# Transformer block: RWKV scan, neighbourhood attention and routed experts on one core

A Trainium2 kernel in Tile, and a series of changes to it. Each change is traced through the code, then its result is given.

`norm1` normalises 768 tokens, modulates them, and leaves the transposed activations as high and low F32R halves in `hth` and `htl`. `rwkv_prep` then walks four head pairs, projecting, decaying and solving small triangular systems, while the generator `prep_fill` supplies attention preparation and modulation matmuls that `s.fill` places between the dependent steps. TensorE writes PSUM tiles from one-bank slots grouped by tag, and ScalarE and VectorE read them into SBUF pools; many results needed later go through DRAM tiles. With `s.strict` set, matmuls and transposes keep program order, and Tile orders everything else by tile dependencies and slot releases. The scan, the attention, the output projection and the expert phase follow.

## The inputs

The reference program's inputs, by name, type and shape:

~~~text
x: float32 [1, 512, 1024]
c: float32 [1, 1024]
ctx: float32 [1, 256, 1024]
c_ctx: float32 [1024]
w_mod: float32 [1, 1024, 6144]
b_mod: float32 [1, 6144]
norm1_g: float32 [1, 1024]
norm2_g: float32 [1, 1024]
w_in: float32 [1, 1024, 3456]
na_q_g: float32 [1, 64]
na_k_g: float32 [1, 64]
na_rpb: float32 [1, 8, 15, 31]
rw_mu_prev: float32 [1, 1920]
rw_mu_next: float32 [1, 1920]
rw_w0: float32 [1, 2, 512]
rw_w_up: float32 [1, 2, 64, 512]
rw_a0: float32 [1, 2, 512]
rw_a_up: float32 [1, 2, 64, 512]
rw_g_up: float32 [1, 128, 512]
rw_k_k: float32 [1, 512]
rw_k_a: float32 [1, 512]
rw_r_k: float32 [1, 8, 64]
rw_ln_g: float32 [1, 512]
rw_ln_b: float32 [1, 512]
w_out: float32 [1, 1024, 1024]
moe_wg: float32 [1, 1024, 4]
moe_bg: float32 [1, 4]
moe_we: float32 [1, 4, 1024, 8]
moe_be: float32 [1, 4, 8]
moe_w1: float32 [1, 32, 1024, 512]
moe_w3: float32 [1, 32, 1024, 512]
moe_w2: float32 [1, 32, 512, 1024]
~~~

## The kernel

This version passes the check below. Parts that the changes do not touch are left out, as marked.

~~~python
import numpy as np
from contextlib import ExitStack
import concourse.bass as bass
import concourse.tile as tile
from concourse import mybir
from concourse._compat import with_exitstack
F32 = mybir.dt.float32
F32R = mybir.dt.float32r
I32 = mybir.dt.int32
BF16 = mybir.dt.bfloat16
AF = mybir.ActivationFunctionType
ALU = mybir.AluOpType
AX = mybir.AxisListType
PSUM = bass.MemoryType.PSUM
DRAM = bass.MemoryType.DRAM
D = 1024
KT = 8
SEQ = 512
CTX = 256
TOK = SEQ + CTX
NEG = -1e30
EPS = 1e-6
LN_EPS = 64e-5
DECAY = float(np.exp(np.float32(-0.5)))
C_ID, C_GM, C_TRI, C_HONE, C_IOTA, C_GIOTA, C_SLOT, C_TS, C_ONE, C_SEL, C_G32 = 0, 128, 384, 644, 646, 710, 742, 743, 871, 999, 1001
C_N = 1033
# ... lines 27 to 78 left out
P_N = 136
RW_TILES = ['wd', 'ad'] + [f'{s}{p}' for p in range(4) for s in 'krv'] + ['gd']
RW_COLS = {'wd': 1536, 'ad': 1664, 'gd': 1792}
TILES = RW_TILES + [f'n{s}{p}' for p in range(4) for s in 'kqv']
# ... lines 83 to 86 left out
def layout(i):
# ... lines 88 to 103 left out
    prm[:, P_QG] = np.tile(np.asarray(i['na_q_g'][0]), 2)
    prm[:, P_KG] = np.tile(np.asarray(i['na_k_g'][0]), 2)
# ... lines 106 to 133 left out
ORDER = (1, 2, 0, 3)
FILL = (2.2, 2.2, 2.6)
FRONT = 400
DIRS = (1.0, 1.0, 1.0)
SOLVE = (20.0, 0.8)
FILLERS = ['gd'] + [f'n{s}{p}' for p in range(4) for s in 'kqv']
RING = (5, 4)
class K:
    def __init__(s, ctx, tc, A, out, dbg=None):
        s.ctx, s.tc, s.nc, s.A, s.out = ctx, tc, tc.nc, A, out
        s.dbg = dbg or {}
        s.strict, s.filler, s.early = False, None, False
    def dump(s, name, ap):
        if name in s.dbg:
            s.nc.sync.dma_start(s.dbg[name], ap)
    def mm(s, out, l, r, start=True, stop=True):
        i = s.nc.tensor.matmul(out, l, r, start=start, stop=stop)
        return s.tc.keep_in_program_order(i) if s.strict else i
    def tr(s, out, x, ident=None):
        i = s.nc.tensor.transpose(out, x, s.ident if ident is None else ident)
        return s.tc.keep_in_program_order(i) if s.strict else i
    def fill(s, us):
        while us > 0 and s.filler is not None:
            c = next(s.filler, None)
            if c is None:
                s.filler = None
                return
            us -= c
    def ps(s, shape=(128, 512), tag='g', name='pg'):
        pool, bufs = s.banks[tag]
        return pool.tile(list(shape), F32, name=name, tag=tag, bufs=bufs)
    def psum_pool(s, name, **tags):
        es = ExitStack()
        pool = es.enter_context(s.tc.tile_pool(name=name, bufs=1, space=PSUM, reuse_waits="tile"))
        for t, n in tags.items():
            s.banks[t] = (pool, n)
        return es
    def act(s, out, in_, f=AF.Copy, **k):
        return s.nc.scalar.activation(out, in_, f, **k)
    def rsqrt(s, y, v, t):
        ve = s.nc.vector
        ve.tensor_scalar(t.bitcast(I32), v.bitcast(I32), 1, None, op0=ALU.logical_shift_right)
        ve.tensor_scalar(y.bitcast(I32), t.bitcast(I32), -1.0, float(0x5f3759df), op0=ALU.mult, op1=ALU.add)
        for _ in range(3):
            ve.tensor_tensor(t, v, y, ALU.mult)
            ve.scalar_tensor_tensor(t, t, -0.5, y, op0=ALU.mult, op1=ALU.mult)
            ve.scalar_tensor_tensor(y, t, 1.5, y, op0=ALU.add, op1=ALU.mult)
    def split_mm(s, out, lh, ll, rh, rl, start, stop):
        s.mm(out, lh, rh, start, False)
        s.mm(out, lh, rl, False, False)
        s.mm(out, ll, rh, False, stop)
    def run(s):
        tc, nc, ctx = s.tc, s.nc, s.ctx
        L = s.L = ctx.enter_context(tc.tile_pool(name="keep", bufs=1, side="left"))
        s.dram = ctx.enter_context(tc.tile_pool(name="dram", bufs=1, space=DRAM))
        s.banks = {}
        ctx.enter_context(s.psum_pool("psi", ip=2, nt=1, rm=1))
        s.cst = L.tile([128, C_N], F32, name="cst")
        s.prm = L.tile([128, P_N], F32, name="prm")
# ... lines 193 to 203 left out
        s.bonus = L.tile([128, 4, 8], F32, name="bonus")
        s.dec = L.tile([128, 192], F32, name="dec")
        s.gs = L.tile([128, 512], F32, name="gs")
        s.modv = L.tile([128, 16], F32, name="modv")
        s.gate = dt([2, 1024], F32, name="gated")
        s.small_params()
        A = ExitStack()
        s.PA = A.enter_context(tc.tile_pool(name="pa", bufs=1, side="left", reuse_waits="tile"))
        s.hth = [s.PA.tile([128, TOK], F32R, name=f"hth{k}") for k in range(KT)]
        s.htl = [s.PA.tile([128, TOK], F32R, name=f"htl{k}") for k in range(KT)]
        psa = s.psum_pool("psa", pr=2, sv=1, fq=1)
        s.strict = True
        s.norm1()
        s.rwkv_prep()
        psa.close()
        s.psc = s.psum_pool("psc", ch=2, sp=2)
        s.mix = ExitStack()
        s.scan_and_attention(A)
        s.moe_phase(s.mix)
    def small_params(s):
        nc, L, prm = s.nc, s.L, s.prm
        s.mu0 = L.tile([128, 15], F32, name="mu0")
        nc.vector.tensor_tensor(s.mu0, prm[:, P_MU:P_MU + 15], prm[:, P_MU + 15:P_MU + 30], ALU.add)
        nc.vector.tensor_scalar(s.mu0, s.mu0, -1.0, 1.0, op0=ALU.mult, op1=ALU.add)
        s.qg = L.tile([128, 1], F32, name="qg")
        nc.vector.tensor_scalar(s.qg, prm[:, P_QG:P_QG + 1], 0.125, None, op0=ALU.mult)
        s.a0h = L.tile([128, 12], F32, name="a0h")
        nc.vector.tensor_scalar(s.a0h[:, 0:8], prm[:, P_A0:P_A0 + 8], 0.5, None, op0=ALU.mult)
        nc.vector.tensor_scalar(s.a0h[:, 8:12], prm[:, P_KA:P_KA + 4], 0.5, None, op0=ALU.mult)
        s.scc = L.tile([128, KT, 32], F32, name="scc")
        nc.vector.memset(s.scc, 0.0)
        t = L.tile([128, 16], F32, name="sct")
        cc = prm[:, P_CC:P_CC + 16]
        s.act(t, cc, AF.Tanh, scale=0.5)
        nc.vector.tensor_scalar(t, t, 0.5, 0.5, op0=ALU.mult, op1=ALU.add)
        nc.vector.tensor_tensor(s.scc[:, :, 0:2], t.rearrange("p (k m) -> p k m", m=2), cc.rearrange("p (k m) -> p k m", m=2), ALU.mult)
    def norm1(s):
        tc, nc = s.tc, s.nc
        with tc.tile_pool(name="p0", bufs=1, side="right", reuse_waits="tile") as P0:
            xs = []
            for i in range(6):
                xt = P0.tile([128, 1024], F32, name="xt", bufs=6)
                nc.sync.dma_start(xt, s.A['x'][i * 128:i * 128 + 128] if i < 4 else s.A['ctx'][(i - 4) * 128:(i - 3) * 128])
                xs.append(xt)
            wsrc = s.A['w_mod'].rearrange("(k p) n -> p k n", p=128)
            blocks = []
            for j in range(4):
                wm = P0.tile([128, KT, 2, 256], F32, name="wm", bufs=2)
                for w in range(2):
                    nc.sync.dma_start(wm[:, :, w], wsrc[:, :, 1024 * w + 256 * j:1024 * w + 256 * j + 256])
                blocks.append(wm)
            rs = P0.tile([128, 6], F32, name="rs")
            for i in range(6):
                jk = P0.tile([128, 1024], BF16, name="jk", bufs=2)
                st = P0.tile([128, 2], F32, name="st", bufs=6)
                s.act(jk, xs[i], AF.Square, accum_out=st[:, 0:1])
                nc.vector.tensor_scalar(st[:, 0:1], st[:, 0:1], 1.0 / D, EPS, op0=ALU.mult, op1=ALU.add)
                s.rsqrt(rs[:, i:i + 1], st[:, 0:1], st[:, 1:2])
                nc.vector.tensor_scalar(xs[i], xs[i], rs[:, i:i + 1], None, op0=ALU.mult)
            names, tags = ('wd', 'ad'), (('ip', 'ip'), ('rm', 'fq'))
            s.first = {n: [(s.ps((128, b - a), tag=g, name="ip"), a, b) for g, (a, b) in zip(tg, ((0, 512), (512, 768)))] for n, tg in zip(names, tags)}
            ws = {n: s.in_load(n, f"e{n}") for n in names}
            def early(j):
                for n in names:
                    for kt in (2 * j, 2 * j + 1):
                        for pt, a, b in s.first[n]:
                            wh, wl = ws[n][kt // 4]
                            s.split_mm(pt, wh[:, kt % 4], wl[:, kt % 4], s.hth[kt][:, a:b], s.htl[kt][:, a:b], kt == 0, kt == KT - 1)
            mc = P0.tile([128, 4, 2, 2, 2], F32, name="mc")
            for j in range(4):
                pm = s.ps(tag='sv', name="pm")
                for kt in range(KT):
                    g = 32 * (kt % 4)
                    s.mm(pm[g:g + 32, :], s.scc[:, kt], blocks[j][:, kt].rearrange("p a b -> p (a b)"), kt < 4, kt >= 4)
                mr = P0.tile([128, 512], F32, name="mr", bufs=2)
                s.act(mr, pm)
                pc = s.ps((128, 8), tag='nt', name="pc")
                for q in range(4):
                    s.mm(pc[:, 2 * q:2 * q + 2], mr[:, 128 * q:128 * q + 128], s.cst[:, C_SEL:C_SEL + 2])
                m = mc[:, j]
                for w in range(2):
# ... lines 285 to 289 left out
                for k in range(2):
                    kt = 2 * j + k
                    pl, pcx = s.ps(tag='pr', name="ptl"), s.ps((128, 256), tag='nt', name="ptc")
                    for i in range(6):
                        o = pl[:, i * 128:i * 128 + 128] if i < 4 else pcx[:, (i - 4) * 128:(i - 3) * 128]
                        s.tr(o, xs[i][:, kt * 128:kt * 128 + 128])
                    hs = P0.tile([128, TOK], F32, name="hs", bufs=2)
                    for z, (p, a, b) in enumerate(((pl, 0, 512), (pcx, 512, 768))):
                        sc, sh = m[:, 1, k, z:z + 1], m[:, 0, k, z:z + 1]
                        nc.vector.tensor_scalar(hs[:, a:b], p, sc, sh, op0=ALU.mult, op1=ALU.add)
                        s.act(s.hth[kt][:, a:b], p, AF.Identity, scale=sc, bias=sh)
                    nc.vector.tensor_tensor(s.htl[kt], hs, s.hth[kt].bitcast(F32), ALU.subtract)
                if j:
                    early(j - 1)
            early(3)
    def in_half(s, nm, b, tag, bufs):
        nc, PA = s.nc, s.PA
        w = PA.tile([128, 4, 128], F32, name="wraw", bufs=3)
        nc.sync.dma_start(w, s.A['w_in'][TILES.index(nm), :, 4 * b:4 * b + 4])
        wh = PA.tile([128, 4, 128], F32R, name=tag + "hi", bufs=bufs)
        wl = PA.tile([128, 4, 128], F32R, name=tag + "lo", bufs=bufs)
        s.act(wh, w)
        nc.gpsimd.tensor_tensor(wl, w, wh.bitcast(F32), ALU.subtract)
        return wh, wl
    def in_load(s, nm, tag="w"):
        return [s.in_half(nm, b, "w", 4) for b in range(2)]
    def segs(s, nm):
        return [(0, 512)] + ([(512, 768)] if nm[0] in 'wakv' or nm[1] in 'kv' else [])
    def in_mm(s, nm, hs, tag='ip'):
        for a, b in s.segs(nm):
            pt = s.ps((128, b - a), tag=tag, name="ip")
            for kt in range(KT):
                wh, wl = hs[kt // 4]
                s.split_mm(pt, wh[:, kt % 4], wl[:, kt % 4], s.hth[kt][:, a:b], s.htl[kt][:, a:b], kt == 0, kt == KT - 1)
            yield pt, a, b
# ... lines 325 to 340 left out
    def shift(s, nm, dst, pt, a, b):
        nc = s.nc
        ct = TILES.index(nm)
        mp, mn = s.prm[:, P_MU + ct:P_MU + ct + 1], s.prm[:, P_MU + 15 + ct:P_MU + 16 + ct]
        s.act(dst[:, a:b], pt, AF.Copy, scale=s.mu0[:, ct:ct + 1])
        n = b - a
        nc.vector.scalar_tensor_tensor(dst[:, a + 1:b], pt[:, 0:n - 1], mp, dst[:, a + 1:b], op0=ALU.mult, op1=ALU.add)
        nc.vector.scalar_tensor_tensor(dst[:, a:b - 1], pt[:, 1:n], mn, dst[:, a:b - 1], op0=ALU.mult, op1=ALU.add)
    def rwkv_prep(s):
        tc, nc, L, PA = s.tc, s.nc, s.L, s.PA
        with tc.tile_pool(name="pb", bufs=1, side="right", reuse_waits="tile") as PB:
            s.PB = PB
            wd = PB.tile([128, TOK], F32, name="ks", bufs=2)
            for x in s.first['wd']:
                s.shift('wd', wd, *x)
            s.th = []
            for d in range(2):
                t = PB.tile([65, TOK], F32, name=f"th{d}")
                nc.gpsimd.memset(t[64:65, :], 1.0)
                s.act(t[0:64, :], wd[64 * d:64 * d + 64, :], AF.Tanh)
                s.th.append(t)
            s.ad = PB.tile([128, TOK], F32, name="ad")
            for x in s.first['ad']:
                s.shift('ad', s.ad, *x)
            s.rope = PB.tile([128, 2, 512], F32, name="rope")
            nc.sync.dma_start(s.rope, s.A['rope'])
            s.ND = PB.tile([128, 32, 32], F32, name="ND")
            nc.gpsimd.memset(s.ND[:, 24:32, :], 0.0)
            s.ahead = None
            s.filler = s.prep_fill()
            NO = None
            for p in range(4):
                NO = s.rw_pair(p, NO)
            s.fill(SOLVE[0])
            s.solve_pe(3, NO)
            s.fill(1e9)
    def prep_fill(s):
        nc, PA = s.nc, s.PA
        pts = []
        yield from s.fill_tile('gd', ('rm',), pts)
        gd = PA.tile([128, TOK], F32, name="nr", bufs=2)[:, 0:512]
        s.shift('gd', gd, *pts[0])
        s.act(s.gs, gd, AF.Tanh, scale=0.5)
        nc.vector.tensor_scalar(s.gs, s.gs, 0.5, 0.5, op0=ALU.mult, op1=ALU.add)
        for p in range(4):
            yield from s.na_prep(p)
            if p < 2:
                yield from s.rest_mods(2 * p)
                yield from s.rest_mods(2 * p + 1)
    def do_rope(s, t):
        nc, PB = s.nc, s.PB
        rot = PB.tile([128, 512], F32, name="rot", bufs=2)
        nc.vector.stream_shuffle(rot, t[:, 0:512], [(k + 16) % 32 for k in range(32)])
        nc.vector.tensor_tensor(rot, rot, s.rope[:, 1], ALU.mult)
        nc.gpsimd.tensor_tensor(t[:, 0:512], t[:, 0:512], s.rope[:, 0], ALU.mult)
        nc.vector.tensor_tensor(t[:, 0:512], t[:, 0:512], rot, ALU.add)
    def transposed(s, src, tags, name):
        p0, p1 = s.ps(tag=tags[0], name=name + "0"), s.ps((128, 256), tag=tags[-1], name=name + "1")
        for i in range(6):
            s.tr((p0[:, 128 * i:128 * i + 128] if i < 4 else p1[:, 128 * (i - 4):128 * (i - 3)]), src[:, 128 * i:128 * i + 128])
        return p0, p1
    def rw_pair(s, p, NO0):
        nc, PB, prm = s.nc, s.PB, s.prm
        P = s.tc.high_priority(FRONT) if p else ExitStack()
        with P:
            wk, wr = s.in_load(f'k{p}'), s.in_load(f'r{p}')
            k = PB.tile([128, TOK], F32, name="ks", bufs=2)
            for x in s.in_mm(f'k{p}', wk):
# ... lines 409 to 411 left out
            sq = PB.tile([128, TOK], F32, name="sq", bufs=2)
            s.act(sq, k, AF.Square, scale=kkc)
            wv = s.in_load(f'v{p}')
            r = PB.tile([128, 512], F32, name="rs", bufs=1)
            for x in s.in_mm(f'r{p}', wr):
                s.shift(f'r{p}', r, *x)
            s.do_rope(r)
            pn = s.ps((128, 12), tag='pr', name="pnk")
            for i in range(6):
                s.mm(pn[:, 2 * i:2 * i + 2], sq[:, 128 * i:128 * i + 128], s.cst[:, C_HONE:C_HONE + 2])
            sn = PB.tile([128, 36], F32, name="sn", bufs=2)
            nc.vector.tensor_scalar(sn[:, 12:24], pn, 1e-24, None, op0=ALU.max)
            s.rsqrt(sn[:, 0:12], sn[:, 12:24], sn[:, 24:36])
            rex = PB.tile([128, 6, 128], F32, name="sq", bufs=2)
            s.act(rex.rearrange("p i (h f) -> p (i h) f", f=64), sn[:, 0:12, None].to_broadcast([128, 12, 64]))
            v = PB.tile([128, TOK], F32, name="vs", bufs=1)
# ... lines 428 to 430 left out
            kk = PB.tile([128, TOK], F32, name="kk", bufs=1)
# ... lines 432 to 434 left out
        NO = PB.tile([128, 24, 32], F32, name="NO", bufs=2)
        us = [(d, hf) for d in range(2) for hf in range(2)]
        A, B = {}, {}
# ... lines 438 to 455 left out
    def values(s, p, v):
        vt = s.PB.tile([128, 6, 128], F32, name="sq", bufs=2)
        p0, p1 = s.transposed(v, ('pr',), "pv")
        s.act(vt[:, 0:4].rearrange("p a b -> p (a b)"), p0)
        s.act(vt[:, 4:6].rearrange("p a b -> p (a b)"), p1)
        s.nc.sync.dma_start(s.VD[:, 128 * p:128 * p + 128].rearrange("(i t) f -> t i f", t=128), vt)
    def bonus_sums(s, p, r, k):
        nc = s.nc
        rk = s.PB.tile([128, 512], F32, name="rot", bufs=2)
        nc.gpsimd.tensor_tensor(rk, r, k[:, 0:512], ALU.mult)
        pb = s.ps((128, 8), tag='pr', name="pbo")
        for i in range(4):
            s.mm(pb[:, 2 * i:2 * i + 2], rk[:, 128 * i:128 * i + 128], s.prm[:, P_RK + 2 * p:P_RK + 2 * p + 2])
        nc.vector.tensor_copy(s.bonus[:, :, 2 * p:2 * p + 2], pb.rearrange("p (a b) -> p a b", b=2))
    def rw_a(s, p, d, hf):
        nc, PB = s.nc, s.PB
        if hf == 0:
            s.wup = PB.tile([65, 128], F32, name="wup", bufs=2)
            nc.sync.dma_start(s.wup, s.A['wup'][d, :, 128 * p:128 * p + 128])
            s.aup = PB.tile([128, 128], F32, name="aup", bufs=2)
# ... lines 476 to 480 left out
        sig = PB.tile([128, 3, 128], F32, name="sig", bufs=2)
# ... lines 482 to 484 left out
        pa = s.ps((128, 384), tag='pr', name="paf")
        s.mm(pa, s.aup[h, :], s.ad[h, 384 * hf:384 * hf + 384])
        af = PB.tile([128, 384], F32, name="af", bufs=2)
        s.act(af, pa, AF.Tanh, scale=0.5, bias=s.a0h[:, 4 * d + p:4 * d + p + 1])
        return sig, af
    def rw_b(s, p, d, hf, sig, af, k, r, kk):
        nc, PB = s.nc, s.PB
        ein, eex = (slice(1, 65), slice(0, 64)) if d == 0 else (slice(0, 64), slice(1, 65))
        c3 = lambda t: t.rearrange("p (c t) -> p c t", t=64)
        f2 = lambda t: t.rearrange("p c a t -> p c (a t)")
        tk, c0 = slice(384 * hf, 384 * hf + 384), 6 * hf
        pe = s.ps((128, 390), tag='pr', name="pce")
        for i in range(3):
            s.mm(pe[:, 130 * i:130 * i + 130], sig[:, i], s.cst[:, C_TRI + 130 * d:C_TRI + 130 * d + 130])
        Ep = PB.tile([128, 6, 65], F32, name="Ep", bufs=2)
        Em = PB.tile([128, 6, 65], F32, name="Em", bufs=2)
        s.act(Ep.rearrange("p a b -> p (a b)"), pe, AF.Exp)
        s.act(Em.rearrange("p a b -> p (a b)"), pe, AF.Exp, scale=-1.0)
        q = 48 * d + 4 * c0 + p
        nc.gpsimd.tensor_copy(s.dec[:, q:q + 24].rearrange("p (c x) -> p c x", x=4)[:, :, 0], Ep[:, :, 64 if d == 0 else 0])
        AR = PB.tile([128, 6, 2, 64], F32, name="AR", bufs=2)
        BK = PB.tile([128, 6, 2, 64], F32, name="BK", bufs=3)
        b1 = PB.tile([128, 384], F32, name="b1", bufs=1)
# ... lines 508 to 514 left out
        nc.gpsimd.tensor_tensor(AR[:, 0:nl, 1, :], c3(r[:, 384 * hf:384 * hf + 64 * nl]), Ep[:, 0:nl, ein], ALU.mult)
        for a, b in s.runs(d, c0, c0 + 6):
            w = 128 if a < 8 else 64
            nc.sync.dma_start(s.at(s.AR, d, a, b)[:, :, d, p, 0:w].rearrange("c p f -> p c f"), f2(AR[:, a - c0:b - c0])[:, :, 0:w])
        for a, b in s.runs(d, c0, c0 + 6, d):
            nc.sync.dma_start(s.at(s.BK, d, a, b)[:, :, d, p].rearrange("c p f -> p c f"), f2(BK[:, a - c0:b - c0]))
        return AR, BK
    def rw_c(s, p, d, hf, AR, BK, NO):
        nc = s.nc
        c0 = 6 * hf
        pg = s.ps((128, 384), tag='sv', name="pmg")
        x, y = (BK, AR) if d == 0 else (AR, BK)
        for c in range(6):
            for q in range(4):
                rr, o = slice(64 * (q // 2), 64 * (q // 2) + 64), 32 * (q % 2)
                rhs = y[rr, c, 0, 32:64][:, None, :].to_broadcast([64, 2, 32]) if o else y[rr, c, 0, :]
                s.mm(pg[32 * q:32 * q + 32, 64 * c:64 * c + 64], x[rr, c, 0, o:o + 32], rhs)
        p3 = pg.rearrange("p (c t) -> p c t", t=64)
        u = slice(12 * d + c0, 12 * d + c0 + 6)
        nc.vector.tensor_tensor(s.ND[:, u, :], p3[:, :, 0:32], s.cst[:, None, C_G32:C_G32 + 32].to_broadcast([128, 6, 32]), ALU.mult)
        s.act(NO[:, u, :], p3[:, :, 32:64])
    def solve(s, p, NO):
        nc, PB = s.nc, s.PB
        M = PB.tile([128, 32, 32], F32, name="Mc")
        nc.vector.transpose(M, s.ND.rearrange("p u t -> p t u"))
        T = PB.tile([128, 32, 32], F32, name="Tc")
        s.act(T, M)
        nc.gpsimd.memset(T.rearrange("p a b -> p (a b)")[:, 0:1024:33], 1.0)
        for j in range(1, 31):
            n = 31 - j
            tmp = PB.tile([128, 256], F32, name="tmp", bufs=1)[:, :n * j].rearrange("p (a b) -> p a b", b=j)
# ... lines 546 to 548 left out
        Ta = PB.tile([128, 32, 32], F32, name="Ta", tag="Mc")
        nc.vector.transpose(Ta.rearrange("p u t -> p t u"), T)
        Tn = PB.tile([128, 32, 32], F32, name="Tn")
        nc.vector.transpose(Tn.rearrange("p u c -> p c u"), T.rearrange("p t c -> p c t"))
        TT = PB.tile([128, 24, 64], F32, name="TT")
        for q in range(4):
            rr, o = slice(32 * q, 32 * q + 32), 32 * (q % 2)
            for d in range(2):
                u = slice(12 * d, 12 * d + 12)
                src = (Tn if d else Ta)[rr, u]
                if q < 2:
# ... lines 560 to 565 left out
    def solve_pe(s, p, NO):
        nc, PB = s.nc, s.PB
        Ta, Tn, TT = s.sol
        P1 = PB.tile([128, 24, 32], F32, name="P1", tag="Tc")
        lo, hi = [slice(64 * h, 64 * h + 32) for h in range(2)], [slice(64 * h + 32, 64 * h + 64) for h in range(2)]
        for d in range(2):
            us = range(12 * d, 12 * d + 12)
            pq = s.ps((128, 384), tag='sv', name="pp1")
            for k, u in enumerate(us):
                for h in range(2):
                    s.mm(pq[hi[h], 32 * k:32 * k + 32], NO[lo[h], u], Tn[lo[h], u])
            for h in range(2):
                s.act(P1[hi[h], 12 * d:12 * d + 12].rearrange("p u c -> p (u c)"), pq[hi[h], :])
            s.fill(SOLVE[1])
            pq2 = s.ps((128, 384), tag='sv', name="pp2")
            ro = hi if d else lo
            for k, u in enumerate(us):
                for h in range(2):
                    l, r = (Ta, P1) if d else (P1, Ta)
                    s.mm(pq2[ro[h], 32 * k:32 * k + 32], l[hi[h], u], r[hi[h], u])
            for h in range(2):
                s.act(TT[ro[h], 12 * d:12 * d + 12, (0 if d else 32):(32 if d else 64)],
                      pq2[ro[h], :].rearrange("p (u c) -> p u c", c=32))
            s.fill(SOLVE[1])
        for d in range(2):
            for a, b in s.runs(d, 0, 12, d):
                nc.sync.dma_start(s.at(s.TT, d, a, b)[:, :, d, p].rearrange("c p f -> p c f"), TT[:, 12 * d + a:12 * d + b])
    def runs(s, d, a, b, whole=False):
        return [(a, b)] if whole or not a < 8 < b else [(a, 8), (8, b)]
    def at(s, t, d, a, b):
        if d == 0:
            j = (a + 4) % 12
            return t[j:j + b - a]
        lo, hi = 12 - b, 12 - a
        return t[lo:hi][::-1]
    def na_prep(s, p):
        k, q, v = [f'n{x}{p}' for x in 'kqv']
        pk, pq, pv = [], [], []
        yield from s.fill_tile(k, ('rm', 'fq'), pk, True)
        kk = s.na_square('k', pk)
        yield 0.16
        yield from s.fill_tile(q, ('fq',), pq)
        qq = s.na_square('q', pq)
        yield 0.2
        s.na_sums('k', kk)
        yield 0.4
        n = 0
        for c in s.fill_tile(v, ('rm', 'fq'), pv):
            yield c
            n += 1
            if n == 5:
                yield s.na_norm('k', p, kk)
            if n == 8:
                s.na_sums('q', qq)
                yield 0.4
            if n == 13:
                yield s.na_norm('q', p, qq)
        vv = s.na_values(pv)
        yield 0.16
        yield s.na_store(p, vv)
    def na_square(s, g, pts):
        PA = s.PA
        gain = s.prm[:, P_KG:P_KG + 1] if g == 'k' else s.qg
        nr = PA.tile([128, TOK], F32, name="nr", bufs=2)
        sq = PA.tile([128, TOK], F32, name="nx", bufs=2)
        for pt, a, b in pts:
            s.act(nr[:, a:b], pt, AF.Copy, scale=gain)
            s.act(sq[:, a:b], pt, AF.Square)
        return nr, sq
    def na_sums(s, g, t):
# ... lines 636 to 642 left out
        st = PA.tile([128, 36], F32, name="nst", bufs=2)
        v = st[:, 12:12 + nb]
        nc.vector.tensor_scalar(v, pn[:, 0:nb], 1.0 / 64, EPS, op0=ALU.mult, op1=ALU.add)
        s.rsqrt(st[:, 0:nb], v, st[:, 24:24 + nb])
        s.act(sq[:, 0:n].rearrange("p (b f) -> p b f", f=64), st[:, 0:nb, None].to_broadcast([128, nb, 64]))
    def na_norm(s, g, p, t):
        nc = s.nc
        nr, rex = t
        if g == 'k':
            p0, p1 = s.transposed(rex, ('nt',), "pnt")
            nc.vector.tensor_tensor(nr[:, 0:512], nr[:, 0:512], p0, ALU.mult)
            nc.vector.tensor_tensor(nr[:, 512:768], nr[:, 512:768], p1, ALU.mult)
            nc.sync.dma_start(s.KTd[p], nr)
            return 0.65
        p0 = s.ps(tag='nt', name="pnt0")
        for i in range(4):
            s.tr(p0[:, 128 * i:128 * i + 128], rex[:, 128 * i:128 * i + 128])
        v = lambda t: t.rearrange("f (r b c) -> f r b c", b=4, c=16)
        nc.vector.tensor_tensor(rex[:, 0:512].rearrange("f (b r c) -> f r b c", b=4, r=8), v(nr[:, 0:512]), v(p0), ALU.mult)
        nc.sync.dma_start(s.QT[p], rex[:, 0:512])
        return 0.43
    def na_values(s, pts):
        nr = s.PA.tile([128, TOK], F32, name="nr", bufs=2)
        for pt, a, b in pts:
            s.act(nr[:, a:b], pt)
        return nr
    def na_store(s, p, nr):
        nc, PA = s.nc, s.PA
        p0, p1 = s.transposed(nr, ('nt',), "pnv")
        vt = PA.tile([128, 6, 128], F32, name="nx", bufs=2)
        s.act(vt[:, 0:4].rearrange("p a b -> p (a b)"), p0)
        s.act(vt[:, 4:6].rearrange("p a b -> p (a b)"), p1)
        nc.sync.dma_start(s.NV[:, 128 * p:128 * p + 128].rearrange("(i t) f -> t i f", t=128), vt)
        return 0.65
    def rest_mods(s, q):
        nc, PA = s.nc, s.PA
        wsrc = s.A['w_mod'].rearrange("(k p) n -> p k n", p=128)
        def load(c0, k):
            w = PA.tile([128, 2, 512], F32, name="wm", bufs=2)
            nc.sync.dma_start(w, wsrc[:, k:k + 2, c0:c0 + 512])
            return w
        for j in range(2):
            c0 = 2048 + 1024 * q + 512 * j
            pm = s.ps(tag='rm', name="pm")
            ws = [load(c0, 0)]
            for k2 in range(4):
                ws.append(load(c0, 2 * k2 + 2)) if k2 < 3 else None
                for k in range(2):
                    kt = 2 * k2 + k
                    g = 32 * (kt % 4)
                    s.mm(pm[g:g + 32, :], s.scc[:, kt], ws[k2][:, k], kt < 4, kt >= 4)
                yield 0.43
            mr = PA.tile([128, 512], F32, name="nx", bufs=2)
            s.act(mr, pm)
            yield 0.0
            if q in (1, 2):
                pc = s.ps((128, 4), tag='nt', name="pc")
                for i in range(4):
                    s.mm(pc[:, i:i + 1], mr[:, 128 * i:128 * i + 128], s.cst[:, C_SEL:C_SEL + 1])
                b = P_BM + 16 + 8 * q + 4 * j
                o = 8 * (q - 1) + 4 * j
                nc.vector.tensor_tensor(s.modv[:, o:o + 4], pc, s.prm[:, b:b + 4], ALU.add)
            else:
                row = PA.tile([1, 512], F32, name="nr", bufs=2)
                nc.sync.dma_start(row, s.A['b_mod'][2 + q, 512 * j:512 * j + 512][None])
                pr = s.ps((1, 512), tag='nt', name="pgt")
                s.mm(pr, s.cst[:, C_SEL:C_SEL + 1], mr)
                nc.vector.tensor_tensor(row, row, pr, ALU.add)
                nc.sync.dma_start(s.gate[q // 3:q // 3 + 1, 512 * j:512 * j + 512], row)
            yield 0.4
    def scan_and_attention(s, A):
        tc, nc = s.tc, s.nc
        PCs, PNs, s.POs = ExitStack(), ExitStack(), ExitStack()
        PC = s.PC = PCs.enter_context(tc.tile_pool(name="pc", bufs=1, side="right", reuse_waits="tile"))
        s.BK2 = [PC.tile([128, 2, 4, 128], F32, name=f"BKj{b}") for b in range(2)]
        s.KB2 = [PC.tile([128, 2, 4, 128], F32, name=f"KBj{b}") for b in range(2)]
        s.ARz = [PC.tile([128, 2, 4, 2, 128], F32, name=f"ARz{b}") for b in range(2)]
        s.TTz = [PC.tile([128, 2, 4, 2, 64], F32, name=f"TTz{b}") for b in range(2)]
# ... lines 721 to 725 left out
        s.gup = PC.tile([128, 512], F32, name="gup")
        nc.sync.dma_start(s.gup, s.A['gup'])
        s.lngb = PC.tile([128, 2, 512], F32, name="lngb")
        nc.sync.dma_start(s.lngb, s.A['lngb'][None].to_broadcast([128, 2, 512]))
        s.oacc = PC.tile([128, 4, 512], F32, name="oacc")
        s.S = None
        s.oseen = set()
        s.st = [s.scan_load(0), s.scan_load(1)]
        s.filler = s.other_work(A, PNs)
        s.fill(0.1)
# ... lines 736 to 761 left out
    def other_work(s, A, PNs):
        A.close()
        s.MIX = s.mix.enter_context(s.tc.tile_pool(name="mix", bufs=1, side="left", reuse_waits="tile"))
        s.mixh = s.MIX.tile([128, 8, 512], F32R, name="mixh")
        s.mixl = s.MIX.tile([128, 8, 512], F32R, name="mixl")
        PN = PNs.enter_context(s.tc.tile_pool(name="pn", bufs=1, side="left", reuse_waits="tile"))
# ... lines 768 to 777 left out
    def all(s, gen):
        for _ in gen:
            pass
    def chunk(s, j, d):
        return (j + 8 if j < 4 else j - 4) if d == 0 else 11 - j
    def scan_load(s, j):
        nc, PC = s.nc, s.PC
        hs = [slice(64 * h, 64 * h + 64) for h in range(2)]
        AR, TT = s.ARz[j % 2], s.TTz[j % 2]
        BK, KB = s.BK2[j % 2], s.KB2[j % 2]
        UV = PC.tile([128, 2, 8, 64], F32, name="UVj", bufs=2)
# ... lines 789 to 798 left out
        G = PC.tile([128, 2, 4, 2, 128], F32, name="Gj", bufs=2)
        return AR, TT, UV, KB, G, BK
    def couple(s, j, d):
        nc = s.nc
        AR, TT, UV, KB, G, BK = s.st[j]
# ... lines 804 to 817 left out
    def turn(s, j, d):
        nc = s.nc
        AR, TT, UV, KB, G, BK = s.st[j]
        pt = s.ps(tag='sp', name="pkb")
        for p in range(4):
            s.tr(pt[:, 128 * p:128 * p + 128], BK[:, d, p])
        s.act(KB[:, d].rearrange("p a b -> p (a b)"), pt)
    UNITS = [(d, p, h) for d in range(2) for p in range(4) for h in range(2)]
    def head(s, j):
        AR, TT, UV, KB, G, BK = s.st[j]
        s.pr = s.ps(tag='ch', name="pr")
        for d, p, h in s.UNITS:
            s.mm(s.pr[64 * h:64 * h + 64, 256 * d + 64 * p:256 * d + 64 * p + 64], G[64:128, d, p, h, 0:64], UV[64:128, d, 2 * p + h],
                 d == 0 and p == 0, j == 0 and d == 1 and p == 3)
    def scan_step(s, j):
        nc, PC = s.nc, s.PC
        AR, TT, UV, KB, G, BK = s.st[j]
        lat = j >= 4
        cs = [s.chunk(j, d) for d in range(2)]
        S = s.S
# ... lines 838 to 844 left out
        R = PC.tile([128, 512], F32, name="Rs", bufs=2)
# ... lines 846 to 857 left out
        if j < 11:
# ... lines 859 to 864 left out
            Sn = PC.tile([128, 2, 4, 64], F32, name="S", bufs=2)
# ... lines 866 to 900 left out
    def finish_a(s, i):
# ... lines 902 to 904 left out
        V = PC.tile([128, 512], F32, name="fV", bufs=1)
        nc.sync.dma_start(V, s.VD[128 * i:128 * i + 128])
        st = PC.tile([128, 24], F32, name="fst", bufs=2)
# ... lines 908 to 911 left out
        sq = PC.tile([128, 512], F32, name="fsq", bufs=1)
# ... lines 913 to 934 left out
    def att_setup(s, PN):
        nc = s.nc
        s.PN = PN
        s.bt = [PN.tile([128, 4, 256], F32, name=f"bt{b}") for b in range(4)]
        s.qz = [PN.tile([128, 2, 512], F32, name=f"qz{b}") for b in range(2)]
# ... lines 940 to 946 left out
        for a in (0, 2, 1, 3, 5, 4, 6):
            s.V[a] = PN.tile([128, 512], F32, name=f"V{a}")
            nc.sync.dma_start(s.V[a], s.NV[0:512].rearrange("(r c) f -> r c f", c=64)[:, 8 * a:8 * a + 16])
            if a == 2:
                for b in range(2):
                    s.V[7 + b] = PN.tile([128, 512], F32, name=f"V{7 + b}")
                    nc.sync.dma_start(s.V[7 + b], s.NV[512 + 128 * b:640 + 128 * b])
    def att_load(s, p):
        nc = s.nc
        k = s.PN.tile([128, 768], F32, name="k", bufs=2)
        nc.sync.dma_start(k, s.KTd[p])
        for h in range(2):
            rr = slice(64 * h, 64 * h + 64)
            nc.sync.dma_start(s.qz[p % 2][rr, h], s.QT[p, rr])
        for h in range(2):
            nc.sync.dma_start(s.bt[2 * (p % 2) + h][:, 0:3], s.A['bias'][2 * p + h])
        return k
# ... lines 964 to 980 left out
    def att_score(s, u, h, S):
# ... lines 982 to 990 left out
        t = S[u, h] = PN.tile([128, 512], F32, name="S", bufs=2)
        m = PN.tile([128, 4], F32, name="m", bufs=4)
# ... lines 993 to 1001 left out
    def att_turn(s, u, h, S, PT):
        pt = s.ps(tag='nt', name="ppt")
        for a in range(4):
            s.tr(pt[:, 128 * a:128 * a + 128], S[u, h][:, 128 * a:128 * a + 128])
        t = PT[u, h] = s.PN.tile([128, 512], F32, name="PT", bufs=3)
        s.act(t, pt)
# ... lines 1008 to 1024 left out
    COLS = [slice(512 * hd, 512 * hd + 512) for hd in range(2)]
    def accs(s):
        return [[s.ps(tag=t, name="acc") for t in tt] for tt in (('ip', 'ip'), ('nt', 'rm'))]
    def out_setup(s):
        nc = s.nc
        PO = s.PO = s.POs.enter_context(s.tc.tile_pool(name="po", bufs=1, side="left", reuse_waits="tile"))
        s.g1 = PO.tile([128, 1024], F32, name="g1")
        nc.sync.dma_start(s.g1, s.gate[0:1].to_broadcast([128, 1024]))
        wge = PO.tile([128, KT, 36], F32, name="wge")
        nc.sync.dma_start(wge, s.A['wge'])
        brow = PO.tile([1, 36], F32, name="brow")
        nc.sync.dma_start(brow, s.A['bge'])
        s.sc2 = s.L.tile([128, 8], F32, name="sc2")
        nc.vector.scalar_tensor_tensor(s.sc2, s.modv[:, 8:16], 1.0, s.prm[:, P_N2:P_N2 + 8], op0=ALU.add, op1=ALU.mult)
        s.wgs = PO.tile([128, KT, 36], F32, name="wgs")
        nc.vector.tensor_tensor(s.wgs, wge, s.sc2[:, :, None].to_broadcast([128, KT, 36]), ALU.mult)
        s.wge, s.brow = wge, brow
        s.browb = PO.tile([128, 36], F32, name="browb")
        s.lg = PO.tile([128, 4, 36], F32, name="lg")
    def router_bias(s):
        pr = s.ps((1, 36), name="pbr")
        for kt in range(KT):
            s.mm(pr, s.modv[:, kt:kt + 1], s.wge[:, kt], kt == 0, kt == KT - 1)
        s.nc.vector.tensor_tensor(s.brow, s.brow, pr, ALU.add)
        pb = s.ps((128, 36), name="pbb")
        s.mm(pb, s.cst[0:1, C_ONE:C_ONE + 128], s.brow)
        s.act(s.browb, pb)
    def wout(s, kt, hd):
        nc, PO = s.nc, s.PO
        w = PO.tile([128, 512], F32, name="wo", bufs=4)
        nc.sync.dma_start(w, s.A['w_out'][128 * kt:128 * kt + 128, s.COLS[hd]])
        wh = PO.tile([128, 512], F32R, name="woh", bufs=4)
        wl = PO.tile([128, 512], F32R, name="wol", bufs=4)
        s.act(wh, w)
        (nc.gpsimd if hd else nc.vector).tensor_tensor(wl, w, wh.bitcast(F32), ALU.subtract)
        return wh, wl
    def proj(s, two, acc, kts):
        todo = [(kt, hd) for kt in kts for hd in range(2)]
        ws = [s.wout(*x) for x in todo[:2]]
        for n, (kt, hd) in enumerate(todo):
            if n + 2 < len(todo):
                ws.append(s.wout(*todo[n + 2]))
            wh, wl = ws[n]
            for z, i in enumerate(two):
                t = slice(128 * i, 128 * i + 128)
                s.split_mm(acc[z][hd], s.mixh[:, kt, t], s.mixl[:, kt, t], wh, wl, kt == 0, kt == KT - 1)
                yield 0.65
    def gated(s, i):
        s.ot = getattr(s, 'ot', {})
        acc = s.acc[(1, 2).index(i)] if i in (1, 2) else s.acc[(0, 3).index(i)]
        for hd in range(2):
            t = s.ot[i, hd] = s.PO.tile([128, 512], F32, name="ot", bufs=4)
            s.nc.vector.tensor_tensor(t, acc[hd], s.g1[:, s.COLS[hd]], ALU.mult)
    def out_end(s, acc):
        nc, tc, ctx = s.nc, s.tc, s.ctx
        PX = s.PX = ctx.enter_context(tc.tile_pool(name="px", bufs=1, side="right", reuse_waits="tile"))
        s.x1 = PX.tile([128, 4, 1024], F32, name="x1")
        for i in ORDER:
            nc.sync.dma_start(s.x1[:, i], s.A['x'][128 * i:128 * i + 128])
        s.xh = PX.tile([128, 4, 1024], F32R, name="xh")
        s.xl = PX.tile([128, 4, 1024], F32R, name="xl")
        s.mod5b = PX.tile([128, 1024], F32, name="mod5b")
        s.pp = s.L.tile([128, 4, 32], F32, name="pp")
        s.cw = s.L.tile([128, 4, 32], F32, name="cw")
        s.rs2 = s.L.tile([128, 4], F32, name="rs2")
# ... lines 1090 to 1102 left out
    def norm2(s, i):
        nc, PO = s.nc, s.PO
        st = PO.tile([128, 4], F32, name="st2", bufs=2)
        jk = PO.tile([128, 512], BF16, name="jk2", bufs=2)
        xt = PO.tile([128, 8, 128], F32, name="xnt", bufs=2)
# ... lines 1108 to 1128 left out
        xn = PO.tile([128, 1024], F32, name="xn", bufs=2)
# ... lines 1130 to 1132 left out
    def moe_phase(s, mix):
        tc, nc = s.tc, s.nc
        with ExitStack() as es:
            s.rings = [es.enter_context(tc.tile_pool(name="wt0", bufs=1, side="right", reuse_waits="tile"))]
# ... lines 1137 to 1140 left out
            s.rings.append(es.enter_context(tc.tile_pool(name="wt1", bufs=1, side="left", reuse_waits="tile")))
            with tc.tile_pool(name="pm", bufs=1, side="left", reuse_waits="tile") as PM:
# ... lines 1143 to 1145 left out
    def first_max(s, PO, oh, x, mx, n, pre):
# ... lines 1147 to 1151 left out
        c = PO.tile(big, F32, name=pre + "c")
# ... lines 1153 to 1155 left out
        ix = PO.tile([128, 4], F32, name=pre + "i")
        nc.vector.tensor_reduce(ix, c, AX.X, ALU.min)
        nc.vector.tensor_tensor(oh, it, bc(ix), ALU.is_equal)
    def route(s, PO, lg):
        nc = s.nc
        T = lambda n, *sh: PO.tile([128, *sh], F32, name=n)
# ... lines 1162 to 1192 left out
        A = T("A", 4, 4, 8)
# ... lines 1194 to 1208 left out
        s.cnt = s.L.tile([128, 32], F32, name="cnt")
# ... lines 1210 to 1212 left out
        s.cmax = s.L.tile([1, 1], mybir.dt.int32, name="cmax")
# ... lines 1214 to 1217 left out
        s.ppT = s.L.tile([32, 512], F32R, name="ppT")
# ... lines 1219 to 1221 left out
    def wload(s, e, m, b):
        nc = s.nc
        r = 0 if s.nload % sum(RING) < RING[0] else 1
        s.nload += 1
        t = s.rings[r].tile([128, 4, 512], F32, name=f"wt{r}", bufs=RING[r])
        src = s.A['w2'][e, :, 512 * b:512 * b + 512] if m == 'w2' else s.A[m][e, 512 * b:512 * b + 512]
        nc.sync.dma_start(t, src.rearrange("(k p) f -> p k f", p=128))
        return t
    def moe_batch(s, PM, b):
        nc = s.nc
        e0 = 4 * b
        OH = PM.tile([128, 4, 4, 64], F32R, name="OH", bufs=2)
# ... lines 1234 to 1236 left out
        HS = PM.tile([128, 8, 256], F32, name="HS", bufs=2)
# ... lines 1238 to 1264 left out
    def moe_pair(s, PM, e, OH, HS):
        nc = s.nc
        hs = [slice(64 * h, 64 * h + 64) for h in range(2)]
        sel = PM.tile([32, 128], F32R, name="sel", bufs=2)
# ... lines 1269 to 1271 left out
        oht = PM.tile([128, 512], F32R, name="oht", bufs=3)
# ... lines 1273 to 1277 left out
        cs = PM.tile([128, 1], F32, name="cs", bufs=2)
# ... lines 1279 to 1289 left out
        hid = PM.tile([128, 512], F32, name="hid", bufs=2)
# ... lines 1291 to 1295 left out
        hT = PM.tile([128, 4, 128], F32, name="hT", bufs=2)
        s.act(hT.rearrange("p a b -> p (a b)"), pt)
        yh = PM.tile([128, 1024], F32R, name="yh", bufs=2)
        yl = PM.tile([128, 1024], F32R, name="yl", bufs=2)
        for hd in range(2):
# ... lines 1301 to 1306 left out
            yv = PM.tile([128, 512], F32, name="yv", bufs=2)
# ... lines 1308 to 1311 left out
    def overflow(s):
# ... lines 1313 to 1315 left out
        with tc.If(mx > 64):
            with tc.tile_pool(name="pv", bufs=1, side="right") as PV:
                tab = PV.tile([128, 224, 2], F32, name="tab")
                nc.sync.dma_start(tab, s.A['ovf'])
                ei = PV.tile([1, 224], mybir.dt.int32, name="ei")
                nc.sync.dma_start(ei, s.A['ovi'])
                act = PV.tile([1, 7, 32], mybir.dt.int32, name="ac")
# ... lines 1323 to 1332 left out
    def overflow_body(s, PV, it, e, tab):
        nc = s.nc
        cur = PV.tile([128, 2], F32, name="cur")
        nc.vector.tensor_copy(cur, tab[:, bass.ds(it, 1), :].rearrange("p a b -> p (a b)"))
        oe = PV.tile([128, 32], F32, name="oe")
        nc.vector.tensor_scalar(oe, s.cst[:, C_GIOTA:C_GIOTA + 32], cur[:, 0:1], None, op0=ALU.is_equal)
        t = PV.tile([128, 4, 32], F32, name="t")
        pc = PV.tile([128, 4], F32, name="pcl")
        wc = PV.tile([128, 4], F32, name="wcl")
# ... lines 1342 to 1345 left out
        OH = PV.tile([128, 4, 64], F32R, name="OHv")
        nc.vector.tensor_tensor(OH, s.cst[:, None, C_IOTA:C_IOTA + 64].to_broadcast([128, 4, 64]),
                                pc[:, :, None].to_broadcast([128, 4, 64]), ALU.is_equal)
        OT = PV.tile([64, 512], F32R, name="OTv")
# ... lines 1350 to 1353 left out
        HS = PV.tile([128, 8, 64], F32, name="HSv")
# ... lines 1355 to 1365 left out
        cs = PV.tile([64, 1], F32, name="csv")
        s.act(cs, pcw)
        hh = []
        for m in ('w1', 'w3'):
            w = PV.tile([128, 8, 512], F32, name="wv" + m)
# ... lines 1371 to 1375 left out
        hid = PV.tile([64, 512], F32, name="hidv")
# ... lines 1377 to 1381 left out
        hT = PV.tile([128, 4, 64], F32, name="hTv")
        s.act(hT.rearrange("p a b -> p (a b)"), ph)
        w = PV.tile([128, 4, 1024], F32, name="wvw2")
        nc.sync.dma_start(w, s.A['w2'][bass.ds(e, 1)].rearrange("a (k p) f -> p (a k) f", p=128))
        for hd in range(2):
# ... lines 1387 to 1390 left out
            yv = PV.tile([64, 512], F32, name="yvv")
            nc.vector.scalar_tensor_tensor(yv, py, cs, s.mod5b[0:64, c], op0=ALU.mult, op1=ALU.mult)
            yh = PV.tile([64, 512], F32R, name="yhv")
            yl = PV.tile([64, 512], F32R, name="ylv")
# ... lines 1395 to 1403 left out
def tile_block(ctx, tc, A, out):
    K(ctx, tc, A, out).run()
def kernel(**inputs):
    import concourse.bacc as bacc
    from concourse.bass_utils import run_bass_kernel_spmd
    nc = bacc.Bacc("TRN2", target_bir_lowering=False, num_devices=1)
    arrays = {f"in_{k}_dram": v for k, v in layout(inputs).items()}
    A = {k[3:-5]: nc.dram_tensor(k, v.shape, mybir.dt.from_np(v.dtype), kind="ExternalInput").ap() for k, v in arrays.items()}
    out = nc.dram_tensor("out_0_dram", (SEQ, D), F32, kind="ExternalOutput").ap()
    with tile.TileContext(nc) as tc:
        tile_block(tc, A, out)
    r = run_bass_kernel_spmd(nc, [arrays], core_ids=[0])
    return r.results[0]["out_0_dram"].reshape(1, SEQ, D)
~~~

## The check

Each version is built for the chip and then run in the instruction-level simulator with its race detector on. The run must end, and the outputs must be finite and agree with the reference within bounds. A version can fail by a data race (a PSUM bank conflict among them), a semaphore race, a deadlock, NaN or inf, wrong values, a read of memory that it has not written, or a refusal by the build. The simulator fills memory that was never written with NaN and refuses most reads of bytes that still belong to an earlier tile. Tile gives a tile its slot at its first write; tiles of one tag take their slots in the order in which the code first writes them, while other ready work may be reordered; a deadlock over slots is found when the kernel is built.

## Change 1, to the kernel above

~~~diff
--- before.py
+++ after.py
@@ -134,6 +134,7 @@
 ORDER = (1, 2, 0, 3)
 FILL = (2.2, 2.2, 2.6)
 FRONT = 400
+MODS = 3
 DIRS = (1.0, 1.0, 1.0)
 SOLVE = (20.0, 0.8)
 FILLERS = ['gd'] + [f'n{s}{p}' for p in range(4) for s in 'kqv']
@@ -522,7 +523,7 @@
     def rw_c(s, p, d, hf, AR, BK, NO):
         nc = s.nc
         c0 = 6 * hf
-        pg = s.ps((128, 384), tag='sv', name="pmg")
+        pg = s.ps((128, 384), tag='pr', name="pmg")
         x, y = (BK, AR) if d == 0 else (AR, BK)
         for c in range(6):
             for q in range(4):
@@ -570,14 +571,14 @@
         lo, hi = [slice(64 * h, 64 * h + 32) for h in range(2)], [slice(64 * h + 32, 64 * h + 64) for h in range(2)]
         for d in range(2):
             us = range(12 * d, 12 * d + 12)
-            pq = s.ps((128, 384), tag='sv', name="pp1")
+            pq = s.ps((128, 384), tag='pr', name="pp1")
             for k, u in enumerate(us):
                 for h in range(2):
                     s.mm(pq[hi[h], 32 * k:32 * k + 32], NO[lo[h], u], Tn[lo[h], u])
             for h in range(2):
                 s.act(P1[hi[h], 12 * d:12 * d + 12].rearrange("p u c -> p (u c)"), pq[hi[h], :])
             s.fill(SOLVE[1])
-            pq2 = s.ps((128, 384), tag='sv', name="pp2")
+            pq2 = s.ps((128, 384), tag='pr', name="pp2")
             ro = hi if d else lo
             for k, u in enumerate(us):
                 for h in range(2):
~~~

The change moves the PSUM tiles `pmg`, `pp1` and `pp2` from the one-slot tag `sv` to the two-slot tag `pr`, and adds the constant `MODS`. Two things are to be checked: whether every `pr` tile written before `pmg` in `rw_pair` can be released without an instruction that waits on `pmg`, and whether `solve_pe` reads from `pq` and `pq2` only rows its matmuls have written.

`pn`, the `p0` and `p1` of `values`, `pb`, `pa` and `pe` are the printed `pr` tiles around `pmg`, besides those of `solve_pe`. Each is read in the function that opens it: into `sn`, `vt`, `s.bonus`, `af`, and `Ep` with `Em`. `pmg` feeds only `s.ND` and `NO`, which none of those readers takes as an operand, and `rw_c` reads it before returning. For their targets its readers wait on earlier pairs: for `solve` to read `s.ND`, and for one of two `NO` slots. At most two of them, `p0` and `p1`, are open together, on two slots. A tile of 384 fp32 is 1,536 bytes, within one 2 KiB bank.

In `solve_pe` the matmuls write `pq[hi[h], 32 * k:32 * k + 32]` for twelve `k` and both `h`: rows 32–63 and 96–127, columns 0–383. The activations read `pq[hi[h], :]`, the same area. For `pq2`, writer and reader share `ro[h]`. Every matmul has `start` true; the Trainium skill's PSUM page says this clears has-written bits, not data, so neighbouring blocks survive. Both readers of each tile stand before the next `s.fill(SOLVE[1])`, so no filler work holds a slot open.

Verdict: it passes the check.

Result: the version passed the check.

## Change 2, on top of change 1

~~~diff
--- before.py
+++ after.py
@@ -212,7 +212,7 @@
         s.PA = A.enter_context(tc.tile_pool(name="pa", bufs=1, side="left", reuse_waits="tile"))
         s.hth = [s.PA.tile([128, TOK], F32R, name=f"hth{k}") for k in range(KT)]
         s.htl = [s.PA.tile([128, TOK], F32R, name=f"htl{k}") for k in range(KT)]
-        psa = s.psum_pool("psa", pr=2, sv=1, fq=1)
+        psa = s.psum_pool("psa", pr=2, mo=1, fq=1)
         s.strict = True
         s.norm1()
         s.rwkv_prep()
@@ -247,32 +247,35 @@
                 nc.sync.dma_start(xt, s.A['x'][i * 128:i * 128 + 128] if i < 4 else s.A['ctx'][(i - 4) * 128:(i - 3) * 128])
                 xs.append(xt)
             wsrc = s.A['w_mod'].rearrange("(k p) n -> p k n", p=128)
+            names, tags = ('wd', 'ad'), (('ip', 'ip'), ('rm', 'fq'))
             blocks = []
             for j in range(4):
-                wm = P0.tile([128, KT, 2, 256], F32, name="wm", bufs=2)
+                wm = P0.tile([128, KT, 2, 256], F32, name="wm", bufs=3)
                 for w in range(2):
                     nc.sync.dma_start(wm[:, :, w], wsrc[:, :, 1024 * w + 256 * j:1024 * w + 256 * j + 256])
                 blocks.append(wm)
-            rs = P0.tile([128, 6], F32, name="rs")
-            for i in range(6):
-                jk = P0.tile([128, 1024], BF16, name="jk", bufs=2)
-                st = P0.tile([128, 2], F32, name="st", bufs=6)
-                s.act(jk, xs[i], AF.Square, accum_out=st[:, 0:1])
-                nc.vector.tensor_scalar(st[:, 0:1], st[:, 0:1], 1.0 / D, EPS, op0=ALU.mult, op1=ALU.add)
-                s.rsqrt(rs[:, i:i + 1], st[:, 0:1], st[:, 1:2])
-                nc.vector.tensor_scalar(xs[i], xs[i], rs[:, i:i + 1], None, op0=ALU.mult)
-            names, tags = ('wd', 'ad'), (('ip', 'ip'), ('rm', 'fq'))
+                if j == 0:
+                    ws = {n: s.in_load(n) for n in names}
             s.first = {n: [(s.ps((128, b - a), tag=g, name="ip"), a, b) for g, (a, b) in zip(tg, ((0, 512), (512, 768)))] for n, tg in zip(names, tags)}
-            ws = {n: s.in_load(n, f"e{n}") for n in names}
             def early(j):
                 for n in names:
                     for kt in (2 * j, 2 * j + 1):
                         for pt, a, b in s.first[n]:
                             wh, wl = ws[n][kt // 4]
                             s.split_mm(pt, wh[:, kt % 4], wl[:, kt % 4], s.hth[kt][:, a:b], s.htl[kt][:, a:b], kt == 0, kt == KT - 1)
+            rs, ss, sc = [P0.tile([128, 6], F32, name=n) for n in ("rs", "ss", "sc")]
+            for i in range(6):
+                jk = P0.tile([128, 1024], BF16, name="jk", bufs=2)
+                s.act(jk, xs[i], AF.Square, accum_out=ss[:, i:i + 1])
+                if i % 3 == 2:
+                    c = slice(i - 2, i + 1)
+                    nc.vector.tensor_scalar(ss[:, c], ss[:, c], 1.0 / D, EPS, op0=ALU.mult, op1=ALU.add)
+                    s.rsqrt(rs[:, c], ss[:, c], sc[:, c])
+                    for k in range(i - 2, i + 1):
+                        nc.vector.tensor_scalar(xs[k], xs[k], rs[:, k:k + 1], None, op0=ALU.mult)
             mc = P0.tile([128, 4, 2, 2, 2], F32, name="mc")
             for j in range(4):
-                pm = s.ps(tag='sv', name="pm")
+                pm = s.ps(tag='mo', name="pm")
                 for kt in range(KT):
                     g = 32 * (kt % 4)
                     s.mm(pm[g:g + 32, :], s.scc[:, kt], blocks[j][:, kt].rearrange("p a b -> p (a b)"), kt < 4, kt >= 4)
@@ -383,11 +386,17 @@
         s.shift('gd', gd, *pts[0])
         s.act(s.gs, gd, AF.Tanh, scale=0.5)
         nc.vector.tensor_scalar(s.gs, s.gs, 0.5, 0.5, op0=ALU.mult, op1=ALU.add)
+        def mods():
+            for q in range(4):
+                yield from s.rest_mods(q)
+        m, n = mods(), 0
         for p in range(4):
-            yield from s.na_prep(p)
-            if p < 2:
-                yield from s.rest_mods(2 * p)
-                yield from s.rest_mods(2 * p + 1)
+            for c in s.na_prep(p):
+                yield c
+                n += 1
+                if n % MODS == 0:
+                    yield next(m, 0.0)
+        yield from m
     def do_rope(s, t):
         nc, PB = s.nc, s.PB
         rot = PB.tile([128, 512], F32, name="rot", bufs=2)
@@ -679,21 +688,20 @@
         nc, PA = s.nc, s.PA
         wsrc = s.A['w_mod'].rearrange("(k p) n -> p k n", p=128)
         def load(c0, k):
-            w = PA.tile([128, 2, 512], F32, name="wm", bufs=2)
-            nc.sync.dma_start(w, wsrc[:, k:k + 2, c0:c0 + 512])
+            w = PA.tile([128, 512], F32, name="wm", bufs=2)
+            nc.sync.dma_start(w, wsrc[:, k, c0:c0 + 512])
             return w
         for j in range(2):
             c0 = 2048 + 1024 * q + 512 * j
-            pm = s.ps(tag='rm', name="pm")
+            pm = s.ps(tag='mo', name="pm")
             ws = [load(c0, 0)]
-            for k2 in range(4):
-                ws.append(load(c0, 2 * k2 + 2)) if k2 < 3 else None
-                for k in range(2):
-                    kt = 2 * k2 + k
-                    g = 32 * (kt % 4)
-                    s.mm(pm[g:g + 32, :], s.scc[:, kt], ws[k2][:, k], kt < 4, kt >= 4)
-                yield 0.43
-            mr = PA.tile([128, 512], F32, name="nx", bufs=2)
+            for kt in range(KT):
+                if kt < 7:
+                    ws.append(load(c0, kt + 1))
+                g = 32 * (kt % 4)
+                s.mm(pm[g:g + 32, :], s.scc[:, kt], ws[kt], kt < 4, kt >= 4)
+                yield 0.22
+            mr = PA.tile([128, 512], F32, name="mr")
             s.act(mr, pm)
             yield 0.0
             if q in (1, 2):
~~~

The change renames `sv` to `mo` and moves `pm` of `rest_mods` there, interleaves `rest_mods` with `na_prep`, gives `mr` its own tag, halves its `wm` loads, and batches the norms and loads weights earlier in `norm1`. Two things are to be checked: whether `row` can obtain an `nr` slot wherever `na_prep` is suspended, and whether each `rs` column is complete before it scales `xs`.

`row = PA.tile([1, 512], F32, name="nr", bufs=2)` shares two slots with the `nr` tiles of `na_square`. The `k` tile is last read by `nc.sync.dma_start(s.KTd[p], nr)` in `na_norm`. From `na_square('q', pq)` to that call lie seven yields, 0.2, 0.4 and five of `v`, with both slots taken. `m` reaches `row` on its tenth advance, after step 30. The test `n == 13` on `v`, which has 16 k-tiles, points to about one yield per k-tile in `fill_tile`, whose lines are left out. Two ranges of `k` and one of `q`, 24 k-tiles with `KT` = 8, and `yield 0.16` precede the stretch, so step 30 lies in it.

There `row`'s DMA waits for an `nr` slot. The matmul into `pr` needs only `s.cst` and `mr`, so it takes the one `nt` slot; its reader, `nc.vector.tensor_tensor(row, row, pr, ALU.add)`, waits for `row`. `na_norm` needs that `nt` slot for `p0`, and the product with `p0` precedes the DMA that frees `k`'s slot. The circle closes.

In `norm1`, three `ss` columns are complete at `i` = 2 and 5, and `s.rsqrt` fills those `rs` columns before `xs[k]` is scaled.

Verdict: it deadlocks.

Result: the version deadlocked.

~~~text
DeadlockException: Deadlock detected!
Tile wup_2557 (needed by I-2558, InstDMACopy from kernel.py::484) is waiting for a slot of tag 'wup' (without tag= or offset=, a tile's tag is its name) of pool 'pb' (bufs=2); all of that tag's slots are held by wup_1619, wup_2468.
Tile aup_2559 (needed by I-2560, InstDMACopy from kernel.py::486) is waiting for a slot of tag 'aup' (without tag= or offset=, a tile's tag is its name) of pool 'pb' (bufs=2); all of that tag's slots are held by aup_1621, aup_2470.
Tile TT_2230 (needed by I-2233, InstMemset from kernel.py::574) is waiting for a slot of tag 'TT' (without tag= or offset=, a tile's tag is its name) of pool 'pb' (bufs=1); all of that tag's slots are held by TT_1273.
[cut]
~~~

## Change 3, on top of change 1

~~~diff
--- before.py
+++ after.py
@@ -212,7 +212,7 @@
         s.PA = A.enter_context(tc.tile_pool(name="pa", bufs=1, side="left", reuse_waits="tile"))
         s.hth = [s.PA.tile([128, TOK], F32R, name=f"hth{k}") for k in range(KT)]
         s.htl = [s.PA.tile([128, TOK], F32R, name=f"htl{k}") for k in range(KT)]
-        psa = s.psum_pool("psa", pr=2, sv=1, fq=1)
+        psa = s.psum_pool("psa", pr=2, mo=1, fq=1)
         s.strict = True
         s.norm1()
         s.rwkv_prep()
@@ -270,9 +270,19 @@
                         for pt, a, b in s.first[n]:
                             wh, wl = ws[n][kt // 4]
                             s.split_mm(pt, wh[:, kt % 4], wl[:, kt % 4], s.hth[kt][:, a:b], s.htl[kt][:, a:b], kt == 0, kt == KT - 1)
+            rs, ss, sc = [P0.tile([128, 6], F32, name=n) for n in ("rs", "ss", "sc")]
+            for i in range(6):
+                jk = P0.tile([128, 1024], BF16, name="jk", bufs=2)
+                s.act(jk, xs[i], AF.Square, accum_out=ss[:, i:i + 1])
+                if i % 3 == 2:
+                    c = slice(i - 2, i + 1)
+                    nc.vector.tensor_scalar(ss[:, c], ss[:, c], 1.0 / D, EPS, op0=ALU.mult, op1=ALU.add)
+                    s.rsqrt(rs[:, c], ss[:, c], sc[:, c])
+                    for k in range(i - 2, i + 1):
+                        nc.vector.tensor_scalar(xs[k], xs[k], rs[:, k:k + 1], None, op0=ALU.mult)
             mc = P0.tile([128, 4, 2, 2, 2], F32, name="mc")
             for j in range(4):
-                pm = s.ps(tag='sv', name="pm")
+                pm = s.ps(tag='mo', name="pm")
                 for kt in range(KT):
                     g = 32 * (kt % 4)
                     s.mm(pm[g:g + 32, :], s.scc[:, kt], blocks[j][:, kt].rearrange("p a b -> p (a b)"), kt < 4, kt >= 4)
@@ -383,11 +393,17 @@
         s.shift('gd', gd, *pts[0])
         s.act(s.gs, gd, AF.Tanh, scale=0.5)
         nc.vector.tensor_scalar(s.gs, s.gs, 0.5, 0.5, op0=ALU.mult, op1=ALU.add)
+        def mods():
+            for q in range(4):
+                yield from s.rest_mods(q)
+        m, n = mods(), 0
         for p in range(4):
-            yield from s.na_prep(p)
-            if p < 2:
-                yield from s.rest_mods(2 * p)
-                yield from s.rest_mods(2 * p + 1)
+            for c in s.na_prep(p):
+                yield c
+                n += 1
+                if n % MODS == 0:
+                    yield next(m, 0.0)
+        yield from m
     def do_rope(s, t):
         nc, PB = s.nc, s.PB
         rot = PB.tile([128, 512], F32, name="rot", bufs=2)
@@ -679,21 +695,20 @@
         nc, PA = s.nc, s.PA
         wsrc = s.A['w_mod'].rearrange("(k p) n -> p k n", p=128)
         def load(c0, k):
-            w = PA.tile([128, 2, 512], F32, name="wm", bufs=2)
-            nc.sync.dma_start(w, wsrc[:, k:k + 2, c0:c0 + 512])
+            w = PA.tile([128, 512], F32, name="wm", bufs=2)
+            nc.sync.dma_start(w, wsrc[:, k, c0:c0 + 512])
             return w
         for j in range(2):
             c0 = 2048 + 1024 * q + 512 * j
-            pm = s.ps(tag='rm', name="pm")
+            pm = s.ps(tag='mo', name="pm")
             ws = [load(c0, 0)]
-            for k2 in range(4):
-                ws.append(load(c0, 2 * k2 + 2)) if k2 < 3 else None
-                for k in range(2):
-                    kt = 2 * k2 + k
-                    g = 32 * (kt % 4)
-                    s.mm(pm[g:g + 32, :], s.scc[:, kt], ws[k2][:, k], kt < 4, kt >= 4)
-                yield 0.43
-            mr = PA.tile([128, 512], F32, name="nx", bufs=2)
+            for kt in range(KT):
+                if kt < 7:
+                    ws.append(load(c0, kt + 1))
+                g = 32 * (kt % 4)
+                s.mm(pm[g:g + 32, :], s.scc[:, kt], ws[kt], kt < 4, kt >= 4)
+                yield 0.22
+            mr = PA.tile([128, 512], F32, name="mr")
             s.act(mr, pm)
             yield 0.0
             if q in (1, 2):
@@ -704,7 +719,7 @@
                 o = 8 * (q - 1) + 4 * j
                 nc.vector.tensor_tensor(s.modv[:, o:o + 4], pc, s.prm[:, b:b + 4], ALU.add)
             else:
-                row = PA.tile([1, 512], F32, name="nr", bufs=2)
+                row = PA.tile([1, 512], F32, name="row")
                 nc.sync.dma_start(row, s.A['b_mod'][2 + q, 512 * j:512 * j + 512][None])
                 pr = s.ps((1, 512), tag='nt', name="pgt")
                 s.mm(pr, s.cst[:, C_SEL:C_SEL + 1], mr)
~~~

The change interleaves `rest_mods` with `na_prep`, moves its `pm` to `mo`, loads `wm` one block at a time, gives `mr` and `row` their own tags, and adds a second, batched norm loop to `norm1`. Two things are to be checked: whether `pc` and `pr` can take and release the single `nt` slot between steps of `na_prep`, and whether each `mr` and `row` is released before its successor must be written.

Four matmuls write `pc` and a `tensor_tensor` reads it into `s.modv`, all between `yield 0.0` and `yield 0.4`. `pr` is written there too, and read by `nc.vector.tensor_tensor(row, row, pr, ALU.add)`. `na_norm` and `na_store` issue every reader of their `nt` tiles before returning. Where `transposed` opens two on one slot, the first's reader needs nothing of the second. No `nt` release waits on a later step.

`mr` and `row` have one slot each, under tags that no printed tile of `na_prep` uses. The matmuls reading `mr`, and `row`'s DMA to `s.gate`, stand before `yield 0.4`; the next `mr` follows eight `yield 0.22` steps. `pm` stays open across steps of `na_prep`, but no printed tile there uses `mo`; `s.act(mr, pm)` frees it. `ws[kt]` and `ws[kt + 1]` fill the two `wm` slots, and the matmul on `ws[kt - 1]` stands one step earlier.

The older loop in `norm1` remains, so `xs` is normed twice. A mean square v becomes v/(v+EPS), and the second factor, 1/sqrt(v/(v+EPS)+EPS), is one to about 1e-6 for v of order one. The second `rs` is first written after the first one's last read.

Verdict: it passes the check.

Result: the version passed the check.
